# A change to a kernel

A Trainium2 kernel in Tile for eight cores. Each change is traced through the code before it is run; then its result is given, and at the end why.

## The inputs

From the reference program:

~~~python
D_MODEL = 1024
BATCH = 1
SEQ = 512
DEPTH = 2
CHUNK = 64
EPS = 1e-6
N_EVEN = (DEPTH + 1) // 2
N_ODD = DEPTH // 2
A_WIDTH = 512
A_BLOCKS = 8
A_BLOCK = A_WIDTH // A_BLOCKS
CONV_WIDTH = 4
RG_C = 8.0
B_HEADS = 8
B_HEAD_DIM = 64
B_WIDTH = B_HEADS * B_HEAD_DIM
LEFT_CHUNKS = 8
BAND = LEFT_CHUNKS + 1
REL_CLIP = 256
AB_IN = 2 * A_WIDTH + 3 * B_WIDTH
AB_MIX = A_WIDTH + B_WIDTH
C_HEADS = 8
C_DK = 128
C_DV = 128
C_WIDTH = C_HEADS * C_DK
C_IN = 2 * C_HEADS * C_DK + 2 * C_HEADS * C_DV
N_GROUPS = 4
EXPERTS_PER_GROUP = 8
N_EXPERTS = N_GROUPS * EXPERTS_PER_GROUP
TOP_K = 2
D_EXPERT = 512
MOE_BLOCK = 128
kernel_name = "hybrid_rglru_chunkattn_hgrn2_hmoe"
_drawn_inputs = setup_float32
def setup_float32(seed: int = 0) -> dict:
    key = jax.random.key(0)
    ks = jax.random.split(key, 24)
    def nrm(k, shape, scale):
        return jax.random.normal(k, shape, jnp.float32) * scale
    u = jax.random.uniform(ks[11], (N_EVEN, A_WIDTH), jnp.float32, minval=0.9, maxval=0.999)
    log_a = jnp.log(u) / RG_C
    rg_lambda = log_a - jnp.log(-jnp.expm1(log_a))
    return {
        "x": nrm(ks[0], (BATCH, SEQ, D_MODEL), 1.0),
        "norm_mix_g": 1.0 + nrm(ks[1], (DEPTH, D_MODEL), 0.02),
        "norm_ffn_g": 1.0 + nrm(ks[2], (DEPTH, D_MODEL), 0.02),
        "norm_final_g": 1.0 + nrm(ks[3], (D_MODEL,), 0.02),
        "ab_w_in": nrm(ks[4], (N_EVEN, D_MODEL, AB_IN), D_MODEL ** -0.5),
        "ab_conv_w": nrm(ks[5], (N_EVEN, CONV_WIDTH, A_WIDTH), CONV_WIDTH ** -0.5),
        "ab_conv_b": nrm(ks[6], (N_EVEN, A_WIDTH), 0.01),
        "rg_w_a": nrm(ks[7], (N_EVEN, A_BLOCKS, A_BLOCK, A_BLOCK), A_BLOCK ** -0.5),
        "rg_b_a": nrm(ks[8], (N_EVEN, A_WIDTH), 0.01),
        "rg_w_x": nrm(ks[9], (N_EVEN, A_BLOCKS, A_BLOCK, A_BLOCK), A_BLOCK ** -0.5),
        "rg_b_x": nrm(ks[10], (N_EVEN, A_WIDTH), 0.01),
        "rg_lambda": rg_lambda,
        "attn_rel_bias": nrm(ks[12], (N_EVEN, B_HEADS, 2 * REL_CLIP + 1), 0.1),
        "ab_w_out": nrm(ks[13], (N_EVEN, AB_MIX, D_MODEL), AB_MIX ** -0.5),
        "c_w_in": nrm(ks[14], (N_ODD, D_MODEL, C_IN), D_MODEL ** -0.5),
        "c_lb_logits": nrm(ks[15], (N_ODD + 1, C_WIDTH), 0.5),
        "c_norm_g": 1.0 + nrm(ks[16], (N_ODD, C_HEADS * C_DV), 0.02),
        "c_w_out": nrm(ks[17], (N_ODD, C_HEADS * C_DV, D_MODEL), (C_HEADS * C_DV) ** -0.5),
        "moe_router_group": nrm(ks[18], (DEPTH, D_MODEL, N_GROUPS), D_MODEL ** -0.5),
        "moe_router_expert": nrm(ks[19], (DEPTH, D_MODEL, N_EXPERTS), D_MODEL ** -0.5),
        "moe_w_gate": nrm(ks[20], (DEPTH, N_EXPERTS, D_MODEL, D_EXPERT), D_MODEL ** -0.5),
        "moe_w_up": nrm(ks[21], (DEPTH, N_EXPERTS, D_MODEL, D_EXPERT), D_MODEL ** -0.5),
        "moe_w_down": nrm(ks[22], (DEPTH, N_EXPERTS, D_EXPERT, D_MODEL), D_EXPERT ** -0.5),
    }
def setup_float32(seed=0):
    import zlib
    import numpy as np
    out = dict(_drawn_inputs(seed))
    spreads = {}
    factors = {'norm_final_g': 8.991, 'rg_b_a': 22.563, 'rg_b_x': 5.039, 'c_norm_g': 3.296}
    for name, (base, spread) in spreads.items():
        noise = np.random.default_rng([zlib.crc32(name.encode()), seed]).standard_normal(out[name].shape)
        drawn = base * np.exp(spread * noise) if base else spread * noise
        out[name] = __import__('jax').numpy.asarray(drawn.astype(out[name].dtype))
    for name, factor in factors.items():
        out[name] = (out[name] * factor).astype(out[name].dtype)
    return out
def setup_inputs():
    return {k: jnp.asarray(v).astype(jnp.bfloat16) for k, v in setup_float32(0).items()}
~~~

## The kernel

This version passes the check below. Parts that the changes do not touch are left out, as marked.

~~~python
import contextlib
import ml_dtypes
import numpy as np
import concourse.bass as bass
from concourse import mybir
from concourse.kernels.custom_comms import mesh
BF = mybir.dt.bfloat16
F32 = mybir.dt.float32
FR = mybir.dt.float32r
U8 = mybir.dt.uint8
I32 = mybir.dt.int32
ACT = mybir.ActivationFunctionType
OP = mybir.AluOpType
AX = mybir.AxisListType
G = [list(range(8))]
C8 = ("core_a", "core_b", "hbm")
CAP = 64
EPS = 1e-6
OVERFLOW = True
PACE = (2, 4, 0, 0)
def input_shard_spec():
    return {
        "ab_conv_w": (None, None, C8),
        "ab_conv_b": (None, C8),
        "rg_w_a": (None, C8, None, None),
        "rg_b_a": (None, C8),
        "rg_w_x": (None, C8, None, None),
        "rg_b_x": (None, C8),
        "rg_lambda": (None, C8),
        "attn_rel_bias": (None, C8, None),
        "ab_w_out": (None, None, C8),
        "c_lb_logits": (None, C8),
        "c_norm_g": (None, C8),
        "c_w_out": (None, None, C8),
        "moe_router_group": (None, C8, None),
        "moe_router_expert": (None, C8, None),
        "moe_w_gate": (None, C8, None, None),
        "moe_w_up": (None, C8, None, None),
        "moe_w_down": (None, C8, None, None),
    }
def const_table():
    p = np.arange(128)[:, None]
    f = np.arange(128)[None, :]
    ident = (p == f)
    anti = (p + f == 127)
    tri = (p < f)
    iota = np.broadcast_to(np.arange(1, CAP + 1)[None, :], (128, CAP))
    causal = (p <= f)
    tokpt = np.broadcast_to(np.stack([np.tile(p + 1, (1, 4)), np.broadcast_to(np.arange(4)[None, :], (128, 4))], axis=2).reshape(128, 8), (128, 8))
    return np.ascontiguousarray(np.concatenate([ident, anti, tri, causal, iota, tokpt], axis=1).astype(ml_dtypes.bfloat16))
def kernel(tc, ins, outs):
    with contextlib.ExitStack() as es:
        Kernel(tc, ins, outs, es).run()
class Kernel:
    def __init__(self, tc, ins, outs, es):
        self.tc, self.nc, self.ins, self.out = tc, tc.nc, ins, outs[0]
        self.cp = es.enter_context(tc.sbuf_pool(name="cp", bufs=1))
        self.wp = es.enter_context(tc.sbuf_pool(name="wp", bufs=4))
        self.ps = es.enter_context(tc.psum_pool(name="ps", bufs=8))
    fixed = None
    def bank(self, shape, dt=F32):
        if self.fixed:
            self.fixed.append(self.fixed.pop(0))
            b = self.fixed[0][:]
            n = int(np.prod(shape[1:]))
            b = (b if dt is F32 else b.bitcast(dt))[0:shape[0], 0:n]
            if len(shape) == 3:
                b = b.rearrange("p (a b) -> p a b", a=shape[1])
            if len(shape) == 4:
                b = b.rearrange("p (a b c) -> p a b c", a=shape[1], b=shape[2])
            return b
        return self.ps.tile(shape, dt, name="bank", tag="bank")
    @contextlib.contextmanager
    def exchange(self, *outs):
        with self.tc.collective(replica_groups=G, shared_outs=list(outs), sems=len(outs)) as cc:
            sems = list(cc.sems)
            def send(dst, src, **pattern):
                sem = sems.pop(0)
                inc = cc.remote_dma_broadcast_einops(dst, src, remote_sem=sem, **(pattern or {"repeat": "R p f -> S p R f"}))
                cc.wait_inc(sem, inc, acquire=[dst])
            yield send
    def table(self, name):
        return self.nc.scalar.preload_act_table_set(name)
    def after(self, inst, gate):
        info = mybir.DependencyInfo(mybir.DependencyClass.Sync, mybir.DependencyReason.DATA)
        self.tc.add_manual_dep(inst.ins, gate.ins.name, info, reason="pace")
    def run(self):
        with self.tc.manual_schedule(engines={mybir.EngineType.Activation}):
            self.body()
    def body(self):
        with self.stage("m0"):
            self.load_early()
            self.prep()
            mix = self.mixer0()
        with self.stage("e0"):
            h = self.moe(0, mix)
        with self.stage("m1"):
            mix = self.mixer1(h)
        with self.stage("e1"):
            self.moe(1, mix)
    @contextlib.contextmanager
    def stage(self, name):
        with self.tc.sbuf_pool(name=name, bufs=1, reuse_waits="tile") as self.sp:
            yield
    def load_early(self):
        nc, ins, cp, sp = self.nc, self.ins, self.cp, self.sp
        self.wif = sp.tile([128, 8, 320], FR, name="wif", tag="wif")
        self.xn = [sp.tile([128, 1024], BF, name="xn%d" % t, tag="x%d" % t) for t in range(4)]
        xv = ins["x"][0].rearrange("(t p) d -> p t d", p=128)
        tab = const_table()
        self.cb = cp.tile([128, tab.shape[1]], BF, name="cb")
# ... lines 112 to 114 left out
        self.rowsA = sp.tile([32, 128], BF, name="rowsA")
# ... lines 116 to 118 left out
        ext = sp.tile([1, 640], BF, name="ext")
# ... lines 120 to 123 left out
        self.wi = sp.tile([128, 8, 320], BF, name="wi", tag="wi")
# ... lines 125 to 133 left out
        self.wgb = sp.tile([64, 2, 64], BF, name="wgb")
# ... lines 135 to 137 left out
        extd = nc.dram_tensor("extd", [1, 640], BF)
        g.dma_start(out=extd[:, :], in_=ext[:])
        self.toep = sp.tile([128, 512], BF, name="toep")
        src = extd[0:1, 0:512]
        g.dma_start(out=self.toep[:], in_=bass.AP(src.tensor, src.offset, [[1, 128], [1, 512]]))
        self.rowsB = cp.tile([64, 128], BF, name="rowsB")
# ... lines 144 to 148 left out
        self.wr = cp.tile([128, 2, 36], BF, name="wr")
# ... lines 150 to 154 left out
        self.wo = [cp.tile([128, 8, 128], BF, name="wo%d" % l) for l in range(2)]
        self.wc = cp.tile([128, 8, 512], BF, name="wc")
        self.gfin = cp.tile([128, 128], BF, name="gfin")
# ... lines 158 to 166 left out
    def piece(self, dst, src):
        self.pieces.append((dst, src))
    def expert_pieces(self, l, es=(0, 1, 2, 3)):
        ins, wp = self.ins, self.wp
        for e in es:
            wg = wp.tile([128, 8, 512], BF, name="wg")
            wu = wp.tile([128, 8, 512], BF, name="wu")
            wd = wp.tile([128, 4, 1024], BF, name="wd")
            for w, name in ((wg, "moe_w_gate"), (wu, "moe_w_up"), (wd, "moe_w_down")):
                v = ins[name][l, e].rearrange("(k p) f -> p k f", p=128)
                n = v.shape[1] // 2
                for h in range(2):
                    self.piece(w[:, h * n:(h + 1) * n, :], v[:, h * n:(h + 1) * n, :])
            self.wexp.append((wg, wu, wd))
    def fetch(self, n, gate=None):
        for _ in range(min(n, len(self.pieces))):
            dst, src = self.pieces.pop(0)
            d = self.nc.sync.dma_start(out=dst, in_=src)
            if gate is not None:
                self.after(d, gate)
    def prep(self):
# ... lines 188 to 191 left out
        self.hGh = [cp.tile([128, 8, 256], BF, name="hGh%d" % h) for h in range(2)]
        self.mixG = cp.tile([128, 2, 8, 256], BF, name="mixG")
        self.lgG = [cp.tile([128, 8, 74], F32, name="lgG%d" % h) for h in range(2)]
        self.onesb = cp.tile([128, 128], BF, name="onesb")
        nc.vector.memset(self.onesb[:], 1.0)
        self.tokpt = cb[:, 512 + CAP:520 + CAP].rearrange("p (t a) -> p t a", a=2)
        self.iotok = cp.tile([128, 512], mybir.dt.float16, name="iotok")
        one = sp.tile([128, 1], F32, name="one")
        nc.gpsimd.memset(one[:], 1.0)
        nc.vector.tensor_tensor_scan(self.iotok[:], one[:].to_broadcast([128, 512]), one[:].to_broadcast([128, 512]), 0.0, OP.mult, OP.add)
        self.eps = cp.tile([128, 1], F32, name="eps")
        nc.vector.memset(self.eps[:], EPS)
        self.idf = cp.tile([128, 128], F32, name="idf")
        nc.gpsimd.tensor_copy(self.idf[:], self.idb)
        self.causal_i = cp.tile([128, 128], I32, name="ci")
        nc.gpsimd.tensor_copy(self.causal_i[:], cb[:, 384:512])
        self.va = sp.tile([128, 32], F32, name="va")
    def prep_gates(self):
        nc, sp, va = self.nc, self.sp, self.va
        t = sp.tile([64, 8], F32, name="lamt")
        v = nc.vector
        lam = va[0:64, 13:14]
        v.tensor_scalar(t[:, 0:1], lam, -1.0, None, OP.mult)
        v.tensor_tensor(t[:, 0:1], t[:, 0:1], lam, OP.min)
        nc.scalar.activation(t[:, 1:2], t[:, 0:1], ACT.Exp)
        v = nc.vector
        v.tensor_scalar(t[:, 2:3], t[:, 1:2], 1.0, None, OP.add)
        nc.scalar.activation(t[:, 3:4], t[:, 2:3], ACT.Ln)
        v.tensor_scalar(t[:, 4:5], t[:, 2:3], -1.0, None, OP.add)
        v.tensor_scalar(t[:, 5:6], t[:, 4:5], 0.0, None, OP.is_equal)
        v.tensor_tensor(t[:, 3:4], t[:, 3:4], t[:, 5:6], OP.add)
        v.tensor_tensor(t[:, 4:5], t[:, 4:5], t[:, 5:6], OP.add)
        v.reciprocal(t[:, 4:5], t[:, 4:5])
        v.tensor_tensor(t[:, 3:4], t[:, 3:4], t[:, 4:5], OP.mult)
        v.tensor_tensor(t[:, 3:4], t[:, 3:4], t[:, 1:2], OP.mult)
        v.tensor_scalar(t[:, 6:7], lam, 0.0, None, OP.min)
        v.tensor_tensor(t[:, 6:7], t[:, 6:7], t[:, 3:4], OP.subtract)
        self.c8 = sp.tile([64, 2], F32, name="c8")
        v.tensor_scalar(self.c8[:, 0:1], t[:, 6:7], 4.0, None, OP.mult)
        v.tensor_scalar(self.c8[:, 1:2], t[:, 6:7], -4.0, None, OP.mult)
        self.hb = sp.tile([128, 1], F32, name="hb")
        v.tensor_scalar(self.hb[:], va[:, 14:15], 0.5, None, OP.mult)
        self.dconv = sp.tile([64, 4, 2, 64], FR, name="dconv")
        for j in range(4):
            v.tensor_scalar(self.dconv[:, j], self.idf[0:64, 0:64].unsqueeze(1).to_broadcast([64, 2, 64]), va[0:64, 8 + j:9 + j], None, OP.mult)
        self.wgr = sp.tile([64, 128], FR, name="wgr")
        v.tensor_copy(self.wgr[:], self.wgb[:].rearrange("p a b -> p (a b)"))
    def prep_late(self):
# ... lines 240 to 242 left out
        vec = cp.tile([128, 64], F32, name="vec")
        self.vec = vec
        nc.vector.tensor_copy(vec[:], pv[:])
        self.wrf = cp.tile([128, 2, 36], F32, name="wrf")
        for l in range(2):
            nc.vector.tensor_scalar(self.wrf[:, l, :], self.wr[:, l, :], vec[:, bass.ds(self.vpid + 8 * l, 1)], None, OP.mult)
        lt = cp.tile([128, 8], F32, name="lbt")
# ... lines 250 to 258 left out
        self.gmix = cp.tile([128, 1], F32, name="gmix")
        nc.vector.tensor_copy(self.gmix[:], vec[:, bass.ds(self.vpid + 16, 1)])
    def rstd_of(self, ss, n, name):
        nc = self.nc
        o = self.cp.tile([128, n], F32, name="rstd_" + name)
        nc.scalar.activation(o[:], ss, ACT.Ln, scale=1.0 / 1024, bias=self.eps[:])
        nc.scalar.activation(o[:], o[:], ACT.Exp, scale=-0.5)
        return o
    def warm(self, n, gate=None):
        pw = self.bank([128, 480])
        for _ in range(n):
            i = self.nc.tensor.matmul(pw[:], lhsT=self.idb, rhs=self.cb[:, 0:480], start=True, stop=True)
            if gate is not None:
                info = mybir.DependencyInfo(mybir.DependencyClass.NoSync, mybir.DependencyReason.DATA)
                self.tc.add_manual_dep(i.ins, gate.ins.name, info, reason="order")
    def bcast_rows(self, rstd):
        nc, sp = self.nc, self.sp
        hl = sp.tile([128, 2, 4], BF, name="rhl")
# ... lines 277 to 283 left out
        rb = sp.tile([128, 512], F32, name="rb")
        nc.scalar.copy(rb[:], pb[:])
        return rb
    def mixer0(self):
        nc, sp, va = self.nc, self.sp, self.va
        ss = sp.tile([128, 4], F32, name="ss0")
        junk = sp.tile([128, 1024], BF, name="junk", tag="junk")
        xT = sp.tile([128, 8, 512], FR, name="xT")
        for t in range(4):
            nc.scalar.activation(junk[:], self.xn[t][:], ACT.Square, accum_out=ss[:, t:t + 1])
            for h in range(2):
# ... lines 295 to 301 left out
                else:
                    nc.vector.tensor_copy(o, pt[:])
        self.warm(15)
        pv = self.bank([128, 32], BF)
        nc.tensor.transpose(pv[:], self.rowsA[:], self.idb[0:32, 0:32])
# ... lines 307 to 318 left out
        for k in range(8):
            nc.tensor.matmul(zB[:], lhsT=wi[:, k, 128:256], rhs=xT[:, k, :], start=k == 0, stop=k == 7)
        self.prep_gates()
        self.fetch(16)
        xa = sp.tile([64, 515], FR, name="xa", tag="xa")
        nc.gpsimd.memset(xa[:, 0:3].bitcast(F32), 0.0)
        nc.vector.tensor_tensor(xa[:, 3:515], zA[0:64, :], rb[0:64, :], OP.mult)
        self.table("gelu_apprx_tanh_and_others")
        ga = sp.tile([64, 512], F32, name="ga", tag="ga")
        nc.vector.tensor_tensor(ga[:], zA[64:128, :], rb[64:128, :], OP.mult)
        gel = sp.tile([64, 512], F32, name="gel")
        nc.scalar.activation(gel[:], ga[:], ACT.Gelu_apprx_tanh)
        pc = self.bank([128, 512])
        for j in range(4):
# ... lines 333 to 335 left out
        qT = sp.tile([64, 512], FR, name="qT", tag="x0")
        kT = sp.tile([64, 512], FR, name="kT", tag="x1")
        nc.vector.scalar_tensor_tensor(qT[:], zB[0:64, :], 0.125, rb[0:64, :], OP.mult, OP.mult)
        nc.vector.tensor_tensor(kT[:], zB[64:128, :], rb[64:128, :], OP.mult)
        xc = sp.tile([128, 512], FR, name="xc", tag="x2")
# ... lines 341 to 344 left out
        th = sp.tile([128, 512], F32, name="th", tag="x3")
        nc.scalar.activation(th[:], pr[:], ACT.Tanh, scale=0.5, bias=self.hb[:])
        tt = sp.tile([64, 512], F32, name="ttanh", tag="ttanh")
        nc.scalar.activation(tt[:], th[0:64, :], ACT.Tanh, scale=self.c8[:, 1:2], bias=self.c8[:, 1:2])
        self.table("natural_log_exp_and_others")
        td = sp.tile([128, 128], BF, name="td")
# ... lines 351 to 353 left out
        vT = sp.tile([64, 512], BF, name="vT", tag="junk")
# ... lines 355 to 358 left out
        v = sp.tile([128, 4, 64], BF, name="v")
        nc.vector.tensor_copy(v[:], pvt[:])
        pSs = []
        for t in range(4):
            L = (t + 1) * 128
# ... lines 364 to 369 left out
        a = sp.tile([64, 512], F32, name="a")
        l1 = sp.tile([64, 512], F32, name="l1", tag="wif")
        l2 = sp.tile([64, 512], F32, name="l2", tag="junk")
        ix = sp.tile([64, 512], F32, name="ix", tag="xa")
        hs = sp.tile([64, 512], F32, name="hs", tag="ga")
        mix = [self.cp.tile([128, 256], BF, name="mix%d" % h) for h in range(2)]
        P = sp.tile([128, 4, 512], BF, name="P", tag="wi")
        mx = sp.tile([128, 4, 4], F32, name="mx")
        py = self.bank([128, 512])
        for t in range(4):
            nc.vector.tensor_reduce(mx[:, t, 0:1], pSs[t][:, 0:(t + 1) * 128], AX.X, OP.max, negate=True)
        def exp_of(t):
            L = (t + 1) * 128
            nc.scalar.activation(P[:, t, 0:L], pSs[t][:, 0:L], ACT.Exp, bias=mx[:, t, 0:1], accum_out=mx[:, t, 1:2])
        def attend(t):
            L = (t + 1) * 128
            nc.vector.reciprocal(mx[:, t, 2:3], mx[:, t, 1:2])
            nc.vector.tensor_scalar(P[:, t, 0:L], P[:, t, 0:L], mx[:, t, 2:3], None, OP.mult)
            pT = self.bank([128, 4, 128], BF)
            for k in range(t + 1):
                nc.tensor.transpose(pT[:, k, :], P[:, t, k * 128:(k + 1) * 128], self.idb)
            PT = sp.tile([128, 4, 128], BF, name="PT", bufs=2)
            nc.vector.tensor_copy(PT[:, 0:t + 1, :], pT[:, 0:t + 1, :])
            for k in range(t + 1):
                self.last_mm = nc.tensor.matmul(py[64:128, t * 128:L], lhsT=v[:, k, :], rhs=PT[:, k, :], start=k == 0, stop=k == t)
# ... lines 395 to 418 left out
        xres = self.cp.tile([128, 512], F32, name="xres", tag="xres")
        nc.gpsimd.tensor_copy(xres[:].unsqueeze(1), xT[:].bitcast(F32)[:, bass.ds(nc.gpsimd.partition_id(), 1), :])
        return mix, xres
    def moe(self, l, arg):
        nc, tc, cp, sp = self.nc, self.tc, self.cp, self.sp
        last = l == 1
# ... lines 425 to 427 left out
        hT = cp.tile([128, 512], F32, name="hT", tag="hT")
        mixG = [self.mixG[:, h] for h in range(2)]
        sq = cp.tile([128, 512], BF, name="sq")
        lgG, hGh, rstd = self.lgG, self.hGh, []
        lt = cp.tile([128, 4, 37], F32, name="lt")
        lgs = [cp.tile([128, 74], F32, name="lgs%d" % h) for h in range(2)]
        hb = [cp.tile([128, 2, 128], BF, name="hb%d" % h) for h in range(2)]
        hn = cp.tile([128, 512], F32, name="hn32", tag="xres") if last else None
        PEV = {mybir.EngineType.PE, mybir.EngineType.DVE}
        with self.exchange(*mixG) as send:
            for h in range(2):
                send(mixG[h], mix[h][:])
        self.warm(9, self.last_mm)
        with tc.manual_schedule(engines=PEV), self.exchange(lgG[0][:], lgG[1][:], hGh[0][:], hGh[1][:]) as send:
            for h in range(2):
                sl = slice(h * 256, h * 256 + 256)
                for r in range(8):
                    i = nc.tensor.matmul(hp[h][:], lhsT=self.wo[l][:, r, :], rhs=mixG[h][:, r, :], start=r == 0, stop=r == 7)
                    if h == 0 and r == 0:
                        self.fetch(1, i)
                nc.vector.tensor_tensor(hT[:, sl], hp[h][:], res[:, sl], OP.add)
                lg = self.bank([128, 2, 37])
                nc.scalar.activation(sq[:, sl], hT[:, sl], ACT.Square)
                for t in range(2):
                    s2 = slice(h * 256 + t * 128, h * 256 + t * 128 + 128)
                    nc.tensor.matmul(lg[:, t, 0:36], lhsT=hT[:, s2], rhs=self.wrf[:, l, :], start=True, stop=True)
                for t in range(2):
                    s2 = slice(h * 256 + t * 128, h * 256 + t * 128 + 128)
                    nc.tensor.matmul(lg[:, t, 36:37], lhsT=sq[:, s2], rhs=self.onesb[:, 0:1], start=True, stop=True)
                nc.vector.tensor_copy(lgs[h][:], lg[:].rearrange("p t c -> p (t c)"))
                send(lgG[h][:], lgs[h][:])
            pn = self.bank([128, 512])
            for t in range(4):
                s2 = slice(t * 128, t * 128 + 128)
                nc.tensor.transpose(pn[:, s2], hT[:, s2], self.idf[:])
            self.warm(14)
            for h in range(2):
                nc.vector.tensor_reduce(lt[:, 2 * h:2 * h + 2, :].rearrange("p t c -> p (t c)"), lgG[h][:].rearrange("p r c -> p c r"), AX.X, OP.add)
                rs = self.rstd_of(lt[:, 2 * h:2 * h + 2, 36], 2, "m%d" % h)
                rstd.append(rs)
                for t in range(2):
                    nc.scalar.activation(hb[h][:, t, :], pn[:, h * 256 + t * 128:h * 256 + t * 128 + 128], ACT.Copy, scale=rs[:, t:t + 1])
                send(hGh[h][:], hb[h][:].rearrange("p t d -> p (t d)"))
            if last:
                nc.scalar.copy(hn[:], pn[:])
        s4 = sp.tile([128, 4, 8], F32, name="s4")
        col = lambda j: s4[:, :, j:j + 1]
        gl = lt[:, :, 0:4]
        nc.vector.tensor_reduce(col(0), gl, AX.X, OP.max)
        g4 = sp.tile([128, 4, 4], F32, name="g4")
        nc.vector.tensor_tensor(g4[:], gl, col(0).to_broadcast([128, 4, 4]), OP.subtract)
        oh = sp.tile([128, 4, 4], F32, name="oh")
        nc.vector.tensor_scalar(oh[:], g4[:], 0.0, -1e30, OP.is_lt, OP.mult)
        el = sp.tile([128, 4, 32], F32, name="el")
# ... lines 482 to 485 left out
        o1 = sp.tile([128, 4, 32], F32, name="o1")
        nc.vector.tensor_tensor(o1[:], el[:], col(2).to_broadcast([128, 4, 32]), OP.is_equal)
        nc.vector.scalar_tensor_tensor(el[:].rearrange("p t e -> p (t e)"), o1[:].rearrange("p t e -> p (t e)"), -2e30,
                                       el[:].rearrange("p t e -> p (t e)"), OP.mult, OP.add)
        nc.vector.tensor_reduce(col(3), el[:], AX.X, OP.max)
        o2 = sp.tile([128, 4, 32], F32, name="o2")
        nc.vector.tensor_tensor(o2[:], el[:], col(3).to_broadcast([128, 4, 32]), OP.is_equal)
        mine = bass.ds(self.vpid * 4, 4)
        A = sp.tile([128, 4, 4], BF, name="A")
        nc.vector.tensor_tensor(A[:], o1[:, :, mine], o2[:, :, mine], OP.add)
        order = self.es2.enter_context(tc.manual_schedule(engines={mybir.EngineType.PE}))
        pp = self.bank([128, 4, 4])
        nc.tensor.matmul(pp[:], lhsT=self.tri, rhs=A[:], start=True, stop=False, skip_group_check=True)
        for j in range(1, 4):
            nc.tensor.matmul(pp[:, j:4, :], lhsT=self.onesb[:], rhs=A[:, 0:4 - j, :], start=False, stop=j == 3, skip_group_check=True)
        self.warm(3)
        pos = sp.tile([128, 4, 4], F32, name="pos")
        i = nc.vector.scalar_tensor_tensor(pos[:], pp[:], 1.0, A[:], OP.add, OP.mult)
        self.fetch(3, i)
        S = self.slots(pos, hGh)
        tiG = cp.tile([128, 8, 2], F32, name="tiG")
        tail = {}
        def tokens():
            tail["ti"], i = self.slot_tokens(S)
            self.fetch(30 if last else 6, i)
            with self.exchange(tiG[:]) as send:
                send(tiG[:], tail["ti"][:])
        xg = self.dispatch(l, S, hGh, tokens)
        for h in range(2):
            nc.vector.tensor_tensor(g4[:, 2 * h:2 * h + 2, :], g4[:, 2 * h:2 * h + 2, :], rstd[h][:].unsqueeze(2).to_broadcast([128, 2, 4]), OP.mult)
        nc.scalar.activation(g4[:], g4[:], ACT.Exp)
        nc.vector.tensor_reduce(col(1), g4[:], AX.X, OP.add)
        nc.vector.tensor_tensor(col(4), col(3), col(2), OP.subtract)
        for h in range(2):
            nc.vector.tensor_tensor(s4[:, 2 * h:2 * h + 2, 4:5], s4[:, 2 * h:2 * h + 2, 4:5], rstd[h][:].unsqueeze(2), OP.mult)
        nc.scalar.activation(col(4), col(4), ACT.Exp)
        nc.vector.scalar_tensor_tensor(col(5), col(4), 1.0, col(1), OP.add, OP.mult)
        nc.vector.reciprocal(col(5), col(5))
        nc.vector.tensor_tensor(col(6), col(4), col(5), OP.mult)
        gt = sp.tile([128, 2, 4, 4], F32, name="gt")
# ... lines 526 to 528 left out
        ghl = sp.tile([128, 4, 8], BF, name="ghl")
        nc.vector.tensor_copy(ghl[:, :, 0:4], gt[:, 0])
        nc.vector.tensor_tensor(ghl[:, :, 4:8], gt[:, 0], ghl[:, :, 0:4], OP.subtract)
        Aall = sp.tile([128, 4, 32], BF, name="Aall")
        nc.vector.tensor_tensor(Aall[:], o1[:], o2[:], OP.add)
        PTG = sp.tile([128, 8, 1024], BF, name="PTG")
        YG = [sp.tile([128, 8, 128], BF, name="YG%d" % pr) for pr in range(2)]
        V = nc.vector
# ... lines 537 to 541 left out
        cnt = sp.tile([128, 1], I32, name="cnt")
# ... lines 543 to 546 left out
        def combine(s):
            for t in range(4 if last else 2):
                n = 128 if last else 256
                for r in range(8):
                    y, p = YG[s][:, r, :], PTG[:, r, s * 512 + t * n:s * 512 + (t + 1) * n]
                    nc.tensor.matmul(po[t][:], lhsT=p if last else y, rhs=y if last else p, start=s == 0 and r == 0, stop=s == 1 and r == 7)
        with tc.manual_schedule(engines=PEV):
            with self.exchange(YG[0][:]) as send:
                def spread(pr, r0, r1):
                    for r in range(r0, r1):
                        V.tensor_scalar(PTG[:, r, pr * 512:(pr + 1) * 512], self.iotok[:], tiG[:, r, pr:pr + 1], None, OP.is_equal)
                e.append(self.gate_up(l, 1, xg, not last))
                spread(0, 0, 8)
                if not last:
                    hTg = self.hTg = sp.tile([128, 512], F32, name="hTg")
                    V.tensor_scalar(hTg[:], hT[:], self.gmix[:], None, OP.mult)
                e.append(self.gate_up(l, 2, xg, not last))
                Y = self.down(e[:2], 0, gs)
                send(YG[0][:], Y[:], rearrange="R P S F -> S P R F")
                if not last:
                    self.expert_pieces(1, (0, 1))
                spread(1, 0, 4)
                e.append(self.gate_up(l, 3, xg, not last))
                spread(1, 4, 8)
                Y = self.down(e[2:], 1, gs)
                if not last:
                    self.expert_pieces(1, (2, 3))
            combine(0)
        self.beyond(l, cnt, pos, ghl, hn if last else hT, last)
        with self.exchange(YG[1][:]) as send:
            send(YG[1][:], Y[:], rearrange="R P S F -> S P R F")
            if not last:
                self.fetch(2, self.evac)
        self.table("natural_log_exp_and_others")
        combine(1)
        if not last:
            h2 = cp.tile([128, 512], F32, name="h2")
            h16 = cp.tile([128, 512], BF, name="h16")
# ... lines 585 to 589 left out
        h3 = sp.tile([128, 4, 128], F32, name="h3")
        pay = [sp.tile([128, 130], F32, name="pay%d" % h) for h in range(2)]
# ... lines 592 to 594 left out
        ob = sp.tile([128, 4, 1024], BF, name="ob")
        ov = self.out[0].rearrange("(t p) d -> p t d", p=128)
        payG = [sp.tile([128, 8, 130], F32, name="payG%d" % h) for h in range(2)]
# ... lines 598 to 605 left out
        for h in range(2):
            st = sp.tile([128, 2], F32, name="st%d" % h)
# ... lines 608 to 617 left out
    def slots(self, pos, hG):
        nc = self.nc
        P = self.sp.tile([128, 4, 4, CAP], BF, name="Pd")
        for t in range(4):
            nc.vector.tensor_tensor(P[:, t], pos[:, t, :].unsqueeze(2).to_broadcast([128, 4, CAP]),
                                    self.iota.unsqueeze(1).to_broadcast([128, 4, CAP]), OP.is_equal)
        return P
    def dispatch(self, l, P, hGh, then=None):
        nc = self.nc
        xg = self.sp.tile([128, 8, 4 * CAP], BF, name="xg")
# ... lines 628 to 640 left out
    def slot_tokens(self, P):
        nc = self.nc
        w = 2 * CAP
        ti = self.sp.tile([128, 2], F32, name="ti")
        tp = self.sp.tile([128, 2, 2], F32, name="tp")
# ... lines 646 to 655 left out
    def slot_gates(self, P, ghl):
        nc = self.nc
        gs = self.sp.tile([128, 2, 8], F32, name="gs", bufs=2)
        gc = self.sp.tile([128, 2], F32, name="gc", bufs=2)
# ... lines 660 to 672 left out
    def slots_T(self, P):
        nc = self.nc
        w = 2 * CAP
        PT = self.sp.tile([128, 2, 512], BF, name="PTm")
        if w < 128:
            nc.vector.memset(PT[:], 0.0)
        for s in range(2):
            pt = self.bank([128, 512], BF)
            for t in range(4):
                nc.tensor.transpose(pt[0:w, t * 128:(t + 1) * 128], P[:, t, 2 * s:2 * s + 2].rearrange("p e s -> p (e s)"), self.idb)
            i = nc.scalar.copy(PT[0:w, s, :], pt[0:w, :])
        return PT, i
    def gate_up(self, l, e, xg, pace=False):
        nc, sp = self.nc, self.sp
        wg, wu, wd = self.wexp[l * 4 + e]
        pg = self.bank([128, 2, 4, CAP])
        sg = sp.tile([128, 4 * CAP], F32, name="sg", bufs=2)
        he = sp.tile([128, 4, CAP], BF, name="he", bufs=4)
        for i, ww in ((0, wg), (1, wu)):
            for m in range(4):
                for k in range(8):
                    nc.tensor.matmul(pg[:, i, m, :], lhsT=ww[:, k, m * 128:(m + 1) * 128],
                                     rhs=xg[:, k, e * CAP:(e + 1) * CAP], start=k == 0, stop=k == 7)
        nc.scalar.activation(sg[:], pg[:, 0].rearrange("p m s -> p (m s)"), ACT.Silu)
        i = nc.vector.tensor_tensor(he[:].rearrange("p m s -> p (m s)"), pg[:, 1].rearrange("p m s -> p (m s)"), sg[:], OP.mult)
        if pace:
            self.fetch(PACE[e], i)
        return he, wd
    def down(self, hes, pr, gc, name="Y"):
        nc = self.nc
        w = 2 * CAP
        Y = self.sp.tile([128, 8, 128], BF, name=name, bufs=2)
        if w < 128:
            nc.vector.memset(Y[:], 0.0)
        pY = [self.bank([128, 512]) for _ in range(2)]
        for h in range(2):
            for m in range(4):
                for j, (he, wd) in enumerate(hes):
                    nc.tensor.matmul(pY[h][j * CAP:(j + 1) * CAP, :], lhsT=he[:, m, :], rhs=wd[:, m, h * 512:(h + 1) * 512],
                                     start=m == 0, stop=m == 3)
        for h in range(2):
            o = Y[0:w, 4 * h:4 * h + 4, :].rearrange("p s d -> p (s d)")
            if h:
                self.evac = nc.scalar.activation(o, pY[h][0:w, :], ACT.Copy, scale=gc[0:w, pr:pr + 1])
            else:
                nc.vector.tensor_scalar(o, pY[h][0:w, :], gc[0:w, pr:pr + 1], None, OP.mult)
        return Y
    def beyond(self, l, cnt, pos, ghl, res, last):
        nc, tc = self.nc, self.tc
        if OVERFLOW:
            load = nc.values_load(cnt[0:1, 0:1], min_val=0, max_val=512)
            with tc.If(load > CAP):
                self.overflow(l, pos, ghl, res, last)
    def overflow(self, l, pos, ghl, res, last):
# ... lines 727 to 730 left out
        with tc.For_i(0, 512 // CAP - 1):
            nc.vector.tensor_scalar(pos[:], pos[:], float(-CAP), None, OP.add)
            P = self.slots(pos, hGh)
            xg = self.dispatch(l, P, hGh)
            gc = self.slot_gates(P, ghl)
            PT, _ = self.slots_T(P)
# ... lines 737 to 759 left out
    def mixer1(self, arg):
# ... lines 761 to 763 left out
        sq = sp.tile([128, 512], BF, name="sq1")
        s1 = sp.tile([128, 4], F32, name="s1")
        sG = self.cp.tile([128, 8, 4], F32, name="sG")
# ... lines 767 to 778 left out
        def project_z(n, j, h):
            for k in range(8):
                i = nc.tensor.matmul(z[n][h][:], lhsT=wc[:, k, j * 128:(j + 1) * 128], rhs=hGh[h][:, k, :], start=k == 0, stop=k == 7)
            return i
        HALF = [slice(0, 256), slice(256, 512)]
        st = sp.tile([128, 4], F32, name="st1")
# ... lines 785 to 799 left out
        T = lambda n, dt=F32, shape=(128, 512): sp.tile(list(shape), dt, name=n)
        V, A, P = nc.vector, nc.scalar, nc.gpsimd
        zf, uf, l1, l2, lf = T("zf"), T("uf"), T("l1f"), T("l2f"), T("lff")
        zq, uq, eq, zg, sg = T("zq"), T("uq"), T("eq"), T("zg"), T("silg")
        rm, Af = T("rm"), T("Af", BF, (128, 4, 128))
        P.memset(rm[:], 1.0)
        P.memset(rm[:].rearrange("p (c s) -> p c s", s=128)[:, :, 0:1], 0.0)
        P.memset(Af[:], 0.0)
        b, d = T("b", F32, (128, 4, 4, 32)), T("d", F32, (128, 4, 4, 32))
        fl = lambda x: x.rearrange("p t c s -> p (t c s)")
        ch = lambda x: x.rearrange("p t c s -> p (t c) s")
        ga = T("gam", F32, (128, 4, 15))
        qh, kh, qs, ke = [T(n, BF, (128, 4, 4, 32)) for n in ("qh", "kh", "qs", "ke")]
        qr = [T("qr%d" % r, BF, (128, 4, 3 - r, 32)) for r in range(3)]
        kn, v, Vb = [T(n, BF, (128, 4, 128)) for n in ("kn", "v1", "Vb")]
        Vst = T("Vst", F32, (128, 4, 128))
        pa = self.bank([128, 4, 128])
        pU = self.bank([128, 4, 128])
        with self.tc.manual_schedule(engines={mybir.EngineType.DVE}):
            for h, sl in enumerate(HALF):
                V.tensor_tensor(zf[:, sl], z["f"][h][:], rb[:, sl], OP.mult)
                V.tensor_scalar(zf[:, sl], zf[:, sl], -80.0, None, OP.max)
                A.activation(uf[:, sl], zf[:, sl], ACT.Exp, scale=-1.0)
                A.activation(l1[:, sl], uf[:, sl], ACT.Ln, bias=1.0)
                A.activation(l2[:, sl], uf[:, sl], ACT.Ln, scale=self.lb, bias=1.0)
                P.tensor_tensor(zf[:, sl], zf[:, sl], l1[:, sl], OP.add)
            for h, sl in enumerate(HALF):
                V.tensor_tensor(zq[:, sl], z["q"][h][:], rb[:, sl], OP.mult)
                V.tensor_scalar(uq[:, sl], zq[:, sl], -1.0, 80.0, OP.mult, OP.min)
            for sl in HALF:
                A.activation(uq[:, sl], uq[:, sl], ACT.Exp)
                A.activation(uq[:, sl], uq[:, sl], ACT.Ln, bias=1.0)
            for h, sl in enumerate(HALF):
                ts = slice(2 * h, 2 * h + 2)
                mid = b[:, ts, :, 15]
                V.tensor_tensor(lf[:, sl], l2[:, sl], l1[:, sl], OP.subtract)
                V.tensor_tensor_scan(fl(b[:])[:, sl], rm[:, sl], lf[:, sl], 0.0, OP.mult, OP.add)
                i = V.tensor_tensor(ch(d[:, ts]), ch(b[:, ts]), mid.rearrange("p t c -> p (t c)").unsqueeze(2).to_broadcast([128, 8, 32]), OP.subtract)
                V.scalar_tensor_tensor(l1[:, sl], fl(d[:, ts]), -80.0, zf[:, sl], OP.max, OP.add)
                A.activation(fl(kh[:, ts]), l1[:, sl], ACT.Exp, scale=-1.0, bias=self.lnk)
                V.tensor_tensor(ga[:, ts, 10:14], b[:, ts, 3, 31:32].to_broadcast([128, 2, 4]), mid, OP.subtract)
                o = 0
                for r in range(3):
                    V.tensor_tensor(ga[:, ts, o:o + 3 - r], mid[:, :, r + 1:4], mid[:, :, r:r + 1].to_broadcast([128, 2, 3 - r]), OP.subtract)
                    o += 3 - r
                V.tensor_copy(ga[:, ts, 6:10], mid)
                V.tensor_copy(ga[:, ts, 14:15], b[:, ts, 3, 31:32])
                A.activation(ga[:, ts], ga[:, ts], ACT.Exp)
                V.scalar_tensor_tensor(eq[:, sl], fl(d[:, ts]), 80.0, uq[:, sl], OP.min, OP.subtract)
                A.activation(eq[:, sl], eq[:, sl], ACT.Exp)
                for t in range(2 * h, 2 * h + 2):
                    A.activation(v[:, t, :], zv[:, t, :], ACT.Copy, scale=rstd[:, t:t + 1])
                if h == 0:
                    for h2, s2 in enumerate(HALF):
                        V.tensor_tensor(zg[:, s2], z["g"][h2][:], rb[:, s2], OP.mult)
                        P.tensor_scalar(sg[:, s2], zg[:, s2], -1.0, 80.0, OP.mult, OP.min)
            for h, sl in enumerate(HALF):
                ts = slice(2 * h, 2 * h + 2)
                two = range(2 * h, 2 * h + 2)
                for t in two:
                    V.tensor_tensor(ke[:, t], kh[:, t], ga[:, t, 10:14].unsqueeze(2).to_broadcast([128, 4, 32]), OP.mult)
                V.tensor_tensor(fl(qh[:, ts]), zq[:, sl], eq[:, sl], OP.mult)
                pk = self.bank([128, 2, 128], BF)
                for t in two:
                    nc.tensor.transpose(pk[:, t - 2 * h, :], ke[:, t].rearrange("p c s -> p (c s)"), self.idb)
                A.copy(kn[:, ts], pk[:])
                for t in two:
                    nc.tensor.matmul(pU[:, t, :], lhsT=kn[:, t, :], rhs=v[:, t, :], start=True, stop=True)
                for t in two:
                    o = 0
                    for r in range(3):
                        V.tensor_tensor(qr[r][:, t], qh[:, t, r + 1:4], ga[:, t, o:o + 3 - r].unsqueeze(2).to_broadcast([128, 3 - r, 32]), OP.mult)
                        o += 3 - r
                    P.tensor_tensor(qs[:, t], qh[:, t], ga[:, t, 6:10].unsqueeze(2).to_broadcast([128, 4, 32]), OP.mult)
                    for r in range(4):
                        i = nc.tensor.matmul(pa[32 * r:32 * r + 32, t, 32 * r:32 * r + 32], lhsT=kh[:, t, r, :], rhs=qh[:, t, r, :], start=True, stop=True)
                        if r < 3:
                            nc.tensor.matmul(pa[32 * r:32 * r + 32, t, 32 * r + 32:128], lhsT=kh[:, t, r, :], rhs=qr[r][:, t].rearrange("p c s -> p (c s)"), start=True, stop=True)
                if h:
                    self.warm(9, i)
                for r in range(4):
                    rs = slice(32 * r, 32 * r + 32)
                    if r < 3:
                        A.copy(Af[rs, ts, 32 * r + 32:128], pa[rs, ts, 32 * r + 32:128])
                    V.copy_predicated(Af[rs, ts, 32 * r:32 * r + 32], self.causal_i[rs, 32 * r:32 * r + 32].unsqueeze(1).to_broadcast([32, 2, 32]),
                                      pa[rs, ts, 32 * r:32 * r + 32])
                for t in two:
                    if t == 0:
                        V.tensor_copy(Vst[:, 0, :], pU[:, 0, :])
                    elif t < 3:
                        V.scalar_tensor_tensor(Vst[:, t, :], Vst[:, t - 1, :], ga[:, t, 14:15], pU[:, t, :], OP.mult, OP.add)
                    if t < 3:
                        A.copy(Vb[:, t, :], Vst[:, t, :])
                if h == 0:
                    for s2 in HALF:
                        A.activation(sg[:, s2], sg[:, s2], ACT.Exp)
                        A.activation(sg[:, s2], sg[:, s2], ACT.Ln, bias=1.0)
                        A.activation(sg[:, s2], sg[:, s2], ACT.Exp, scale=-1.0)
                        P.tensor_tensor(sg[:, s2], sg[:, s2], zg[:, s2], OP.mult)
            mix = [self.cp.tile([128, 256], BF, name="mix%d" % h) for h in range(2)]
            for h in range(2):
                po = self.bank([128, 256])
                for t2 in range(2):
                    t = 2 * h + t2
                    o = po[:, t2 * 128:(t2 + 1) * 128]
                    if t:
                        nc.tensor.matmul(o, lhsT=Vb[:, t - 1, :], rhs=qs[:, t].rearrange("p c s -> p (c s)"), start=True, stop=False)
                    nc.tensor.matmul(o, lhsT=v[:, t, :], rhs=Af[:, t, :], start=t == 0, stop=True)
                osq = sp.tile([128, 256], BF, name="osq%d" % h)
                A.activation(osq[:], po[:], ACT.Square)
                pq = self.bank([128, 256])
                self.last_mm = nc.tensor.matmul(pq[:], lhsT=self.onesb[:], rhs=osq[:], start=True, stop=True)
                rl = sp.tile([128, 256], F32, name="rl%d" % h)
                A.activation(rl[:], pq[:], ACT.Ln, scale=1.0 / 128, bias=self.eps[:])
                A.activation(rl[:], rl[:], ACT.Exp, scale=-0.5)
                osb = sp.tile([128, 256], F32, name="osb%d" % h)
                V.scalar_tensor_tensor(osb[:], po[:], vec[:, 24:25], sg[:, h * 256:(h + 1) * 256], OP.mult, OP.mult)
                V.tensor_tensor(mix[h][:], osb[:], rl[:], OP.mult)
        return mix, hT
~~~

## The check

Each version is built for the chip and then run in the instruction-level simulator with its race detector on. The run must end, and the outputs must be finite and agree with the reference within bounds. A version can fail by a data race, a semaphore race, a deadlock, NaN or inf, wrong values, a read of memory that it has not written, or a refusal by the build. The simulator fills memory that was never written with NaN and refuses most reads of bytes that still belong to an earlier tile. Tile gives a tile its slot at its first write; tiles of one tag take their slots in the order in which the code first writes them, while other ready work may be reordered; a deadlock over slots is found when the kernel is built.

## Change 1, to the kernel above

~~~diff
--- before.py
+++ after.py
@@ -17,7 +17,7 @@
 CAP = 64
 EPS = 1e-6
 OVERFLOW = True
-PACE = (2, 4, 0, 0)
+PACE = (0, 1, 0, 0)
 def input_shard_spec():
     return {
         "ab_conv_w": (None, None, C8),
@@ -319,7 +319,7 @@
         for k in range(8):
             nc.tensor.matmul(zB[:], lhsT=wi[:, k, 128:256], rhs=xT[:, k, :], start=k == 0, stop=k == 7)
         self.prep_gates()
-        self.fetch(16)
+        self.fetch(15)
         xa = sp.tile([64, 515], FR, name="xa", tag="xa")
         nc.gpsimd.memset(xa[:, 0:3].bitcast(F32), 0.0)
         nc.vector.tensor_tensor(xa[:, 3:515], zA[0:64, :], rb[0:64, :], OP.mult)
@@ -440,11 +440,12 @@
         self.warm(9, self.last_mm)
         with tc.manual_schedule(engines=PEV), self.exchange(lgG[0][:], lgG[1][:], hGh[0][:], hGh[1][:]) as send:
             for h in range(2):
-                sl = slice(h * 256, h * 256 + 256)
                 for r in range(8):
                     i = nc.tensor.matmul(hp[h][:], lhsT=self.wo[l][:, r, :], rhs=mixG[h][:, r, :], start=r == 0, stop=r == 7)
                     if h == 0 and r == 0:
                         self.fetch(1, i)
+            for h in range(2):
+                sl = slice(h * 256, h * 256 + 256)
                 nc.vector.tensor_tensor(hT[:, sl], hp[h][:], res[:, sl], OP.add)
                 lg = self.bank([128, 2, 37])
                 nc.scalar.activation(sq[:, sl], hT[:, sl], ACT.Square)
@@ -460,7 +461,7 @@
             for t in range(4):
                 s2 = slice(t * 128, t * 128 + 128)
                 nc.tensor.transpose(pn[:, s2], hT[:, s2], self.idf[:])
-            self.warm(14)
+            self.warm(20)
             for h in range(2):
                 nc.vector.tensor_reduce(lt[:, 2 * h:2 * h + 2, :].rearrange("p t c -> p (t c)"), lgG[h][:].rearrange("p r c -> p c r"), AX.X, OP.add)
                 rs = self.rstd_of(lt[:, 2 * h:2 * h + 2, 36], 2, "m%d" % h)
@@ -501,7 +502,7 @@
         self.warm(3)
         pos = sp.tile([128, 4, 4], F32, name="pos")
         i = nc.vector.scalar_tensor_tensor(pos[:], pp[:], 1.0, A[:], OP.add, OP.mult)
-        self.fetch(3, i)
+        self.fetch(4, i)
         S = self.slots(pos, hGh)
         tiG = cp.tile([128, 8, 2], F32, name="tiG")
         tail = {}
@@ -563,6 +564,8 @@
                 e.append(self.gate_up(l, 2, xg, not last))
                 Y = self.down(e[:2], 0, gs)
                 send(YG[0][:], Y[:], rearrange="R P S F -> S P R F")
+                if not last:
+                    self.fetch(2, self.evac)
                 if not last:
                     self.expert_pieces(1, (0, 1))
                 spread(1, 0, 4)
@@ -815,6 +818,7 @@
         Vst = T("Vst", F32, (128, 4, 128))
         pa = self.bank([128, 4, 128])
         pU = self.bank([128, 4, 128])
+        nc.tensor.matmul(pa[:].rearrange("p t s -> p (t s)"), lhsT=Af[:, 0, :], rhs=Af[:].rearrange("p t s -> p (t s)"), start=True, stop=True)
         with self.tc.manual_schedule(engines={mybir.EngineType.DVE}):
             for h, sl in enumerate(HALF):
                 V.tensor_tensor(zf[:, sl], z["f"][h][:], rb[:, sl], OP.mult)
@@ -852,7 +856,12 @@
                 if h == 0:
                     for h2, s2 in enumerate(HALF):
                         V.tensor_tensor(zg[:, s2], z["g"][h2][:], rb[:, s2], OP.mult)
-                        P.tensor_scalar(sg[:, s2], zg[:, s2], -1.0, 80.0, OP.mult, OP.min)
+                        V.tensor_scalar(sg[:, s2], zg[:, s2], -1.0, 80.0, OP.mult, OP.min)
+                    for s2 in HALF:
+                        A.activation(sg[:, s2], sg[:, s2], ACT.Exp)
+                        A.activation(sg[:, s2], sg[:, s2], ACT.Ln, bias=1.0)
+                        A.activation(sg[:, s2], sg[:, s2], ACT.Exp, scale=-1.0)
+                        P.tensor_tensor(sg[:, s2], sg[:, s2], zg[:, s2], OP.mult)
             for h, sl in enumerate(HALF):
                 ts = slice(2 * h, 2 * h + 2)
                 two = range(2 * h, 2 * h + 2)
@@ -875,27 +884,17 @@
                         i = nc.tensor.matmul(pa[32 * r:32 * r + 32, t, 32 * r:32 * r + 32], lhsT=kh[:, t, r, :], rhs=qh[:, t, r, :], start=True, stop=True)
                         if r < 3:
                             nc.tensor.matmul(pa[32 * r:32 * r + 32, t, 32 * r + 32:128], lhsT=kh[:, t, r, :], rhs=qr[r][:, t].rearrange("p c s -> p (c s)"), start=True, stop=True)
-                if h:
-                    self.warm(9, i)
-                for r in range(4):
-                    rs = slice(32 * r, 32 * r + 32)
-                    if r < 3:
-                        A.copy(Af[rs, ts, 32 * r + 32:128], pa[rs, ts, 32 * r + 32:128])
-                    V.copy_predicated(Af[rs, ts, 32 * r:32 * r + 32], self.causal_i[rs, 32 * r:32 * r + 32].unsqueeze(1).to_broadcast([32, 2, 32]),
-                                      pa[rs, ts, 32 * r:32 * r + 32])
                 for t in two:
                     if t == 0:
-                        V.tensor_copy(Vst[:, 0, :], pU[:, 0, :])
-                    elif t < 3:
-                        V.scalar_tensor_tensor(Vst[:, t, :], Vst[:, t - 1, :], ga[:, t, 14:15], pU[:, t, :], OP.mult, OP.add)
-                    if t < 3:
-                        A.copy(Vb[:, t, :], Vst[:, t, :])
-                if h == 0:
-                    for s2 in HALF:
-                        A.activation(sg[:, s2], sg[:, s2], ACT.Exp)
-                        A.activation(sg[:, s2], sg[:, s2], ACT.Ln, bias=1.0)
-                        A.activation(sg[:, s2], sg[:, s2], ACT.Exp, scale=-1.0)
-                        P.tensor_tensor(sg[:, s2], sg[:, s2], zg[:, s2], OP.mult)
+                        A.copy(Vst[:, 0, :], pU[:, 0, :])
+                        A.copy(Vb[:, 0, :], pU[:, 0, :])
+            self.warm(9, i)
+            keep = self.causal_i[:].unsqueeze(1).to_broadcast([128, 2, 128])
+            V.copy_predicated(Af[:, 0:2, :], keep, pa[:, 0:2, :])
+            for t in (1, 2):
+                V.scalar_tensor_tensor(Vst[:, t, :], Vst[:, t - 1, :], ga[:, t, 14:15], pU[:, t, :], OP.mult, OP.add)
+                A.copy(Vb[:, t, :], Vst[:, t, :])
+            V.copy_predicated(Af[:, 2:4, :], keep, pa[:, 2:4, :])
             mix = [self.cp.tile([128, 256], BF, name="mix%d" % h) for h in range(2)]
             for h in range(2):
                 po = self.bank([128, 256])
~~~

### Trace

1. Inventory, in diff order.
 - `PACE` becomes `(0, 1, 0, 0)`: counts of weight DMAs after `gate_up`.
 - `fetch(16)` becomes `fetch(15)`.
 - In `moe`, the `hp` matmuls of both halves now precede the first `hT` add; banks `hp[0]`, `hp[1]`, `lg`.
 - `warm(14)` becomes `warm(20)`: one bank, rewritten.
 - `fetch(3, i)` becomes `fetch(4, i)`.
 - A new `fetch(2, self.evac)` for layer 0 sits before `expert_pieces(1, (0, 1))`.
 - A new 512-column matmul writes all of `pa` from `Af`.
 - The `sg` clamp goes to `nc.vector`; its Exp/Ln/Exp/product chain moves to the first loop.
 - The per-quadrant copies into `Af` become two whole predicated copies; `Vst`/`Vb` steps move; `warm(9, i)` leaves the loop.

2. Fetch counts, layer 0. Printed calls up to `gate_up(0, 2)` were 16+1+3+6+2+4 = 32, and are now 15+1+4+6+0+1 = 27 (taking expert 0's `gate_up`, left out, to pace as the others do). The new `fetch(2, self.evac)` makes 29 before `gate_up(0, 3)`. Four experts at 3 weights by 2 halves are 24 pieces. Are expert 3's weights issued before they are read? `gate_up` 2 needs the first 16 expert pieces, or 18 counting `wd`; 27 covers that with up to 9 others ahead. `gate_up` 3 needs 22, and 29 covers it with up to 7 ahead. `down(e[2:])` needs 24, with up to 5 ahead. Which other pieces stand in the list, and whether `load_early` fetches some itself, is left out. On the printed counts there is a margin of five; no printed line shows it exceeded.

3. `wo[1]`, if queued behind the experts, must be in before `moe(1)`, and `wc` before `mixer1`. The count by then is 29 plus the final `fetch(2, self.evac)` = 31, formerly 34. It suffices for up to 7 non-expert pieces. The tiles named in `load_early` are two `wo`, one `wc` and `gfin`; how they are cut is left out. This remains a residual risk, not a finding.

4. Layer 1: 48 expert pieces plus the others. After 31, `moe(1)` takes 1, 4 and 30, so at least 66 are allowed before its first `gate_up`, since `tokens` runs inside `dispatch`. This covers 18 non-expert pieces.

5. Can the new fetch overwrite weights still needed by `overflow`? It runs before `expert_pieces(1, (0, 1))`, so the list holds no layer 1 piece from that call. After the append, `PACE[3]` is 0, and the next fetch is after `self.beyond(...)`. Layer 1 writes to the four-slot `wg`, `wu`, `wd` tags therefore still follow the overflow reads in code.

6. Does the gate make a cycle? `self.evac` is set in `down` at h=1, so it is bound when used, and that activation needs only the first pair's matmuls. If the two pieces are expert 3's `wd`, `down(e[2:])` waits on DMAs that wait on an earlier activation. PE order is down 0, gate_up 3, down 1: the edges all run forward.

7. `hp` reordering. The PE order becomes 8 matmuls on `mixG[0]`, 8 on `mixG[1]`, then `lg` for each half. Both receives belong to the exchange closed above, and neither needs `lgG`, so the PE waiting for `mixG[1]` blocks no peer's send of it. Each `hp` group runs r=0 start to r=7 stop with nothing between. Even if both shared a bank, group 0 is complete before group 1's start clears any bits, and the Trainium skill's PSUM page says that only bits are cleared, not data. `sl` is redefined in the second loop. The fetch gate still binds at h=0, r=0.

8. `warm(20)` writes one `pw` bank with start and stop each time and is never read. It only adds PE time.

9. New matmul into `pa`. `lhsT=Af[:, 0, :]` is [128,128] bf16, rhs [128,512] bf16, output 512 fp32 = 2048 bytes, one bank. The operands are in SBUF and the output in PSUM: legal. Who wrote `Af`? `P.memset(Af[:], 0.0)` comes earlier, and nothing else writes it before. The product is zero everywhere, so the blocks below the diagonal of `pa` are now defined.

10. This moves `pa`'s first write ahead of `pk` and `pU`. Do eight banks lock up? Before it, z has at most six halves and `zv` one, so `pa` can be the eighth. A leftover row-broadcast bank is released by the scalar copy to `rb`, issued before the loop's activations. Should `pa` have to wait for a z bank, the DVE reads `z["f"][h][:]` need only z and `rb`, not `pa`. `pk` then takes a bank of f, q or g, all read by DVE in the first loop, which precedes the `ke` work feeding `pk`. No cycle.

11. Later matmuls into `pa`, r=0: partitions 0:32, columns 0:32, then 32:128. r=1: partitions 32:64, columns 32:64, then 64:128. r=3: columns 96:128 only. Each overwrites with start=True; the clearing of the quadrant's bits leaves the zeros at columns below 32r. Nothing accumulates, so reordering of disjoint blocks is harmless; against the zero matmul they overlap and are ordered by write-after-write.

12. Mask equality. `causal` is `p <= f`. Row p=40 (r=1): columns 0:32 false, Af stays 0; 32:64 causal; 64:128 all true, full copy. That is what the old pair gave. Row 127 keeps column 127 only. Shapes are [128,2,128] for output, mask and data. The mask and `Af` start at partition 0, with only `pa` in PSUM: one PSUM tensor input. Output bf16 goes to SBUF, as in the block form.

13. Is `pa` read while PE writes it? Both predicated copies stand after both halves' matmuls in code, so tracked dependencies put them after t=3's writes. `warm(9, i)` uses a separate bank, and `i` is the t=3, r=3 matmul by then.

14. State recurrence. `A.copy(Vst[:, 0, :], pU[:, 0, :])` and `Vb[:, 0]` take the same source; rounding once from fp32 matches. The ACT read of `pU` against h=1's writes to `pU[:, 2:4]` is one tile in one bank, which is serialized. Then t=1 uses Vst 0 and gamma column 14 of t=1; t=2 uses Vst 1. `Vb` 0, 1, 2 serve t=1, 2, 3 in the output loop. ACT issues the copy of Vb 1 after DVE's step 1; DVE waits on ACT for Vst 0, already issued.

15. `sg` chain: `V.tensor_scalar` reads `zg` and gives min(-zg, 80). Then exp, ln(1+x), exp(-x), times zg: still SiLU. ACT reaches it after h=0's v copies; DVE's `zg` writes precede all DVE h=1 work and wait only on z and `rb`. h=1's activations follow without any circular wait. GpSimd touches only SBUF.

16. Weighing. The riskiest new access is the whole-bank read of `pa`, including blocks no attention matmul writes. The line `nc.tensor.matmul(pa[:]...` over the zeroed `Af` closes it. What remains open is the smaller fetch budget against left-out pieces, with a margin on every printed count. The forecast is a pass.

Verdict before the run: it passes the check (chance of passing: 86 in 100).

### Result

The version passed the check.

## Why change 1 passed

A near version read memory that it had not written, or went out of bounds:

~~~text
concourse.bass_interp.WorkerFailure: Worker process crashed during simulation: 1 (exit code 1), 2 (exit code 1), 3 (exit code 1), 4 (exit code 1), 5 (exit code 1), 6 (exit code 1), 7 (exit code 1), 8 (exit code 1)
Worker 1 raised RuntimeError: Attempt to read data for psum tensor bank_1826 (id: 71) accessed memory that's potentially conflicting with
- bank_1677 (line 72, id: 64)
(The other workers' errors are in this exception's `raised`, and on stderr.)
~~~

From that version to this one:

~~~diff
--- before.py
+++ after.py
@@ -819,4 +819,5 @@
         pa = self.bank([128, 4, 128])
         pU = self.bank([128, 4, 128])
+        nc.tensor.matmul(pa[:].rearrange("p t s -> p (t s)"), lhsT=Af[:, 0, :], rhs=Af[:].rearrange("p t s -> p (t s)"), start=True, stop=True)
         with self.tc.manual_schedule(engines={mybir.EngineType.DVE}):
             for h, sl in enumerate(HALF):
~~~

The easiest break is the widened read in `V.copy_predicated(Af[:, 0:2, :], keep, pa[:, 0:2, :])` and its twin for `2:4`. The attention matmuls write, in strip `32 * r`, only columns from `32 * r` to 127 of each `t`. So 6 of the 16 blocks of 32 by 32 per `t` are never written by them. The old code read only written blocks. The new copies read all 16, and the mask chooses only what lands in `Af`, not what is read.

The added `nc.tensor.matmul(pa[:]...` has an output of 128 partitions by 512 fp32, the whole bank. Its operands are `Af`, already cleared by `P.memset(Af[:], 0.0)`, so every byte of `pa` is owned and zero. Later matmuls all have `start=True` and replace only their own blocks.

The near version lacks exactly that line. Its message says a read of psum tensor `bank_1826` touches memory potentially conflicting with `bank_1677`; the message ties `bank_1826` to no line and `bank_1677` only to line 72, the `self.ps.tile` call that all banks share, but the one line that differs writes only `pa` and ends the failure, so `bank_1826` is `pa`; `bank_1677` is then an earlier tile whose bytes the slot still held. The deciding rule, that most reads of bytes still belonging to an earlier tile are refused, comes from the check's text, and the message shows that this read is one of them. On a chip the mask should discard those stale values (not run).

The trace in hindsight. The forecast was right. Steps 9, 11 and 12 decided it: the zero matmul covers the whole bank, the lower blocks keep zeros, and the mask reproduces the old result. Step 10 is false in "all read by DVE in the first loop": `z["f"]` is read in the first `HALF` loop, `z["q"]` in the second and `z["g"]` in the fourth, though all precede the `ke` work. Step 15 is false in "precede all DVE h=1 work": the h=1 multiplies into `zf` and `zq` come earlier; the `zg` writes precede only the h=1 work of the fourth loop and of the loops after it. Step 1 is false in "moves to the first loop": the `sg` chain moves to the fourth `HALF` loop, under `if h == 0:`. Step 6 is false in "needs only the first pair's matmuls": that activation also reads its scale from `gc`, the gates passed as `gs`, which `down` is handed already made, so no cycle follows. The counts 27, 29 and 31 recount correctly. Steps 2 to 4 rested on left-out pieces, and step 10 on left-out bank allocations; the pass settles these for the simulator.

To carry over. When block reads of a PSUM tile are merged into one masked read, check that every byte of the wider read was written under that tile, because the predicate filters the write and not the read.
